# A change to a kernel

A Trainium2 kernel in raw Bass. Each change is traced through the code before it is run; then its result is given, and at the end why.

## The inputs

From the reference program:

~~~python
D_MODEL = 1024
BATCH = 1
SEQ = 1024
DEPTH = 1
DEC_BATCH = 8
DEC_SEQ = 4
PAST_LEN = 1024
PAGE_SIZE = 128
NSA_HEADS = 8
NSA_KV_HEADS = 2
NSA_HPG = NSA_HEADS // NSA_KV_HEADS
NSA_HEAD_DIM = 64
CMP_BLOCK = 32
SEL_BLOCK = 64
N_SELECT = 16
WINDOW = 512
SEL_Q_BLOCK = 64
WIN_Q_BLOCK = 128
FORCE_SCORE = 1e4
REL_BUCKETS = 32
REL_MAX_DIST = 128
LRU_WIDTH = 512
LRU_BLOCKS = 8
LRU_BLOCK_DIM = LRU_WIDTH // LRU_BLOCKS
CONV_WIDTH = 4
LRU_C = 8.0
GLA_HEADS = 4
GLA_DK = 64
GLA_DV = 128
GLA_RANK = 16
GLA_TAU = 16.0
GLA_CHUNK = 64
D_FF = 4 * D_MODEL
N_BRANCH = 3
BRANCH_WIDTH = 512
NORM_EPS = 1e-6
PROJ_WIDTH = (NSA_HEADS * NSA_HEAD_DIM + 6 * NSA_KV_HEADS * NSA_HEAD_DIM + 3 * NSA_HEADS
              + 2 * LRU_WIDTH + 2 * GLA_HEADS * GLA_DK + 2 * GLA_HEADS * GLA_DV + GLA_RANK
              + N_BRANCH * D_MODEL)
kernel_name = 'hybrid_nsa_rglru_gla_decoder_step'
~~~

The reference program's inputs, by name, type and shape:

~~~text
x_prompt: float32 [1, 1024, 1024]
x_sample: float32 [8, 4, 1024]
cache_nsa_cmp_kv: float32 [1, 80, 128, 2, 2, 64]
cache_nsa_sel_kv: float32 [1, 80, 128, 2, 2, 64]
state_nsa_win_kv: float32 [1, 8, 512, 2, 2, 64]
state_lru_conv: float32 [1, 8, 3, 512]
state_lru_h: float32 [1, 8, 512]
state_gla: float32 [1, 8, 4, 64, 128]
page_table: int32 [8, 8]
rel_bias: float32 [32, 8]
norm_mix_g: float32 [1, 1024]
norm_mlp_g: float32 [1, 1024]
norm_final_g: float32 [1024]
w_in: float32 [1, 1024, 6952]
b_in: float32 [1, 6952]
nsa_cmp_pe: float32 [1, 32, 2, 64]
nsa_cmp_w1: float32 [1, 2, 2048, 64]
nsa_cmp_w2: float32 [1, 2, 64, 64]
lru_gate_w: float32 [1, 2, 8, 64, 64]
lru_gate_b: float32 [1, 2, 512]
lru_lambda: float32 [1, 512]
lru_conv_w: float32 [1, 4, 512]
lru_conv_b: float32 [1, 512]
gla_alpha_w: float32 [1, 16, 256]
gla_alpha_b: float32 [1, 256]
gla_norm_g: float32 [1, 512]
w_branch: float32 [1, 3, 512, 1024]
w_out: float32 [1, 1024, 1024]
mlp_w1: float32 [1, 1024, 4096]
mlp_w2: float32 [1, 4096, 1024]
~~~

## The kernel

This version passes the check below. Parts that the changes do not touch are left out, as marked.

~~~python
import itertools
import math
from contextlib import ExitStack
import numpy as np
import concourse.bass as bass
from concourse import mybir
F32 = mybir.dt.float32
F16 = mybir.dt.float16
I32 = mybir.dt.int32
ACT = mybir.ActivationFunctionType
ALU = mybir.AluOpType
AX = mybir.AxisListType.X
P = 128
D = 1024
KD = D // P
SEQ = 1024
NB = 8
NS = 4
TS = NB * NS
T = SEQ + TS
NT = SEQ // P
CH = T // 3
PAST = 1024
PAGES = PAST // P
H, G, HPG, DH = 8, 2, 4, 64
WIN = 512
CB = 32
# ... lines 28 to 35 left out
WS = 64.0
BIG = 1e30
# ... lines 38 to 46 left out
for _n, _w in (('ident', 128), ('ones', 128), ('winmask', 128), ('gmask', 128), ('gmask_s', 32),
# ... lines 48 to 52 left out
def shape_constants():
    c = np.zeros((P, CW), np.float32)
    def put(name, a):
        o, w = CN[name]
        c[:a.shape[0], o:o + w] = a
# ... lines 58 to 64 stand in the diff
    seq, head, tok = np.arange(P) // 32, np.arange(P) % 32 // NS, np.arange(P) % NS
    grp = head // HPG
    put('headsum', ((seq[:, None] == seq) & (grp[:, None] == grp) & (tok[:, None] == tok)).astype(np.float32))
    put('tokrow', np.concatenate([(np.arange(TS)[:, None] == (4 * hf + seq) * NS + tok).astype(np.float32)
                                  for hf in range(2)], 1))
    put('headhot', (np.arange(24)[None] % 8 == head[:, None]).astype(np.float32))
    put('seqcols', np.broadcast_to((np.arange(NB)[:, None] == np.arange(TS)[None] // NS).reshape(1, -1), (P, 256)))
    put('seqrows', (np.arange(TS)[:, None] // NS == np.arange(NB)[None]).astype(np.float32))
    put('winmask_s', np.where(np.arange(NS)[None] <= tok[:, None], -BIG, 0.0))
    put('blk', np.broadcast_to(np.arange(16.0)[None], (P, 16)))
    b = np.zeros((33, 384), np.float32)
# ... lines 76 to 89 left out
    def sem(self, name, keep=False):
        sems = self.kept if keep else self.stage
        sems.append(self.nc.alloc_semaphore(name, self.pool.pop(0)))
        return sems[-1]
# ... lines 94 to 99 left out
VB_Q, VB_CMP, VB_SEL, VB_WIN, VB_NG, VB_LX, VB_LG = 0, 4, 6, 8, 10, 11, 15
VB_GQ, VB_GK, VB_GV, VB_GA, VB_GG, VB_MG = 19, 21, 23, 27, 28, 32
VG1, VG2, VG3 = 56, 64, 72
V_LGB, V_LAM, V_CW, V_CB, V_GAB, V_GNG = 80, 88, 92, 108, 112, 114
# ... lines 104 to 109 stand in the diff
    return ap.rearrange("p (c n) -> p c n", c=3)
class Dense:
    def __init__(self, k, name, n, ahead=None, split_ahead=1):
        self.k, self.n, self.ahead = k, n, ahead
# ... lines 114 to 124 left out
    def split_hi_ahead(self, act, i=0):
        act.wait_ge(self.loaded[i], 16)
        self.k.nc.scalar.activation(self.k.wH[:, i, :, :], self.k.w32[:, i, :, :], ACT.Copy, scale=WS).then_inc(self.hi, 1)
    def split_lo_ahead(self, dve, i=0):
        dve.wait_ge(self.hi, i + 1)
        self.k.nc.vector.scalar_tensor_tensor(self.k.wL[:, i, :, :], self.k.w32[:, i, :, :], WS, self.k.wH[:, i, :, :],
                                              ALU.mult, ALU.subtract).then_inc(self.lo, 1)
# ... lines 132 to 141 left out
    def split_hi(self, act, i, slot, turn):
# ... lines 143 to 146 left out
        self.k.nc.scalar.activation(self.k.wH[:, slot % 2, :, :], self.k.w32[:, slot, :, :], ACT.Copy,
                                    scale=WS).then_inc(self.hi, 1)
    def split_lo(self, dve, i, slot):
# ... lines 150 to 152 left out
        self.k.nc.vector.scalar_tensor_tensor(self.k.wL[:, slot % 2, :, :], self.k.w32[:, slot, :, :], WS,
                                              self.k.wH[:, slot % 2, :, :], ALU.mult, ALU.subtract).then_inc(self.lo, 1)
# ... lines 155 to 190 left out
class Fill:
    def __init__(self, k, name, first, n, w32, staged, bank, keep=False):
        self.k, self.w32, self.staged, self.bank, self.n = k, w32, staged, bank, n
        self.tiles, self.out = k.gate_tiles[first:first + n], k.gates[first:first + n]
# ... lines 195 to 198 left out
        self.at = 0
# ... lines 200 to 229 left out
    def evacuate(self, act, chunk):
# ... lines 231 to 235 left out
        self.k.nc.scalar.activation(self.staged[:, i % 2, c * CH:(c + 1) * CH], self.k.ps[:, self.bank, 0:CH], ACT.Identity,
                                    bias=self.k.vec[:, b:b + 1], scale=1 / WS).then_inc(self.evacuated, 1)
# ... lines 238 to 243 left out
def front(k, nxt):
# ... lines 245 to 256 left out
    rows_made, rows_out, cols_ready = k.sem("f_brow"), k.sem("f_browout"), k.sem("f_cols")
# ... lines 258 to 277 left out
    def page(eng, n, a):
        if n >= RING:
            eng.wait_ge(page_turned, n - RING + 1)
        at = 2 * n + a
# ... lines 282 to 286 left out
    with ExitStack() as both:
        sb = lambda n, sh, t=F32: both.enter_context(nc.sbuf_tensor("f" + n, sh, t))
        w1, w2, pen = sb("w1", [P, 2, PR, DH]), sb("w2", [P, DH]), sb("pen", [PR, 2, 2, DH])
        with ExitStack() as first:
            sb1 = lambda n, sh, t=F32: first.enter_context(nc.sbuf_tensor("f" + n, sh, t))
            vrows, tbl, tblb = sb1("vrows", [P, P]), sb1("tbl", [33, H]), sb1("tblb", [33, H, P])
            brow = sb1("brow", [P, H, 384])
# ... lines 294 to 297 left out
            DENSE, SCALED, RAW, BIAS, VEC = 0, 2, 4, 6, 0
# ... lines 299 to 366 left out
            def _(pe):
# ... lines 368 to 405 left out
                for t in range(1, NC + 1):
# ... lines 407 to 409 left out
                    if t <= H:
                        h = t - 1
                        pe.wait_ge(spread, 1)
                        if h >= 2:
                            pe.wait_ge(rows_made, h - 1)
                        nc.tensor.matmul(k.ps[:, BIAS + h % 2, 0:384], tblb[:, h, :], k.c('bucket', 33), start=True, stop=True).then_inc(bias_made, 1)
# ... lines 416 to 420 left out
            def _(act):
                def evacuate(e):
                    c, i = e // 2, e % 2
                    act.wait_ge(multiplied, e + 1)
                    nc.scalar.activation(cmpT[:, i, c * CH:(c + 1) * CH], k.ps[:, DENSE + i, 0:CH], ACT.Identity,
                                         bias=k.vec[:, VB_CMP + i:VB_CMP + i + 1], scale=1 / WS).then_inc(evacuated, 1)
# ... lines 427 to 433 left out
                for t in range(NC + 2):
                    if t + 1 < NC:
                        square(t + 1)
                    if t < NC:
# ... lines 438 to 443 left out
                        nc.scalar.copy(xr[:, t % RO, 0:4, 0:n], four(RAW, n)).then_inc(raw_act, 1)
                    if t < 2:
                        act.wait_ge(w_in[t], 16)
                        nc.scalar.activation(k.wH[:, t, :, :], k.w32[:, t, :, :], ACT.Copy, scale=WS).then_inc(w_hi, 1)
                    else:
                        u = t - 2
                        act.wait_ge(scaled, 2 * u + 2)
# ... lines 451 to 457 stand in the diff
                    evacuate(e)
            @block.vector
            def _(dve):
                tt, ts = nc.vector.tensor_tensor, nc.vector.tensor_scalar
                made = [0]
                def settle(ins):
                    made[0] += 1
                    ins.then_inc(step, 1)
                    dve.wait_ge(step, made[0])
                nc.vector.memset(tbl[32:33, :], -BIG).then_inc(table_set, 1)
                def mean(t):
                    dve.wait_ge(summed, t + 1)
                    ts(ms(t), k.sums[0:rows[t], t:t + 1], 1.0 / D, EPS, ALU.mult, ALU.add).then_inc(ms_made, 1)
                mean(0)
                for t in range(NC + 2):
                    if t < NC:
                        n = rows[t]
                        dve.wait_ge(root_made, t + 1)
                        settle(nc.vector.reciprocal(y(t), root(t)))
                        settle(nc.vector.scalar_tensor_tensor(t2(t), y(t), y(t), ms(t), ALU.mult, ALU.mult))
                        settle(ts(t2(t), t2(t), -0.5, 1.5, ALU.mult, ALU.add))
                        if t >= 2:
                            dve.wait_ge(turned, 2 * t - 2)
                        ts(diag[0:n, t % 2, 0:n], k.c('ident')[0:n, 0:n], y(t), t2(t), ALU.mult, ALU.mult).then_inc(diag_made, 1)
# ... lines 482 to 484 left out
                        nc.vector.tensor_copy(xr[:, t % RO, 4:8, 0:n], four(RAW + 1, n)).then_inc(raw_dve, 1)
                    if t + 1 < NC:
                        mean(t + 1)
# ... lines 488 to 494 stand in the diff
                    if 1 <= t <= NC:
                        u = t - 1
                        n = rows[u]
                        for hf in range(2):
                            dve.wait_ge(turned, 2 * u + hf + 1)
                            g = k.vec[:, VG1 + 4 * hf:VG1 + 4 * hf + 4]
                            tt(tmp[:, u % 3, 4 * hf:4 * hf + 4, 0:n], four(SCALED + hf, n), g.unsqueeze(2).broadcast_to([P, 4, n]),
                               ALU.mult).then_inc(scaled, 1)
                    if 1 <= t <= 2:
                        u = t - 1
                        dve.wait_ge(w_hi, u + 1)
                        nc.vector.scalar_tensor_tensor(k.wL[:, u, :, :], k.w32[:, u, :, :], WS, k.wH[:, u, :, :],
                                                       ALU.mult, ALU.subtract).then_inc(w_lo, 1)
                    if t >= 2:
# ... lines 509 to 511 left out
                        tt(k.hL[:, :, c], tmp[:, u % 3, :, 0:rows[u]], k.hH[:, :, c], ALU.subtract).then_inc(lo_made, 1)
# ... lines 513 to 535 left out
        def _(pool):
            for g in range(G):
                for t in range(2):
                    nc.gpsimd.tensor_copy(xp[t * DH:(t + 1) * DH, :, g * SEQ // 2:(g + 1) * SEQ // 2],
                                          cmpT[g * DH:(g + 1) * DH, :, t:SEQ:2]).then_inc(xp_made, 1)
# ... lines 541 to 642 left out
        def _(dve):
# ... lines 644 to 647 left out
            def hidden_out(u):
                dve.wait_ge(hid_turned, u + 1)
                nc.vector.tensor_copy(hidT[:, :, blocks_of(u)],
                                      k.ps[:, HTURN, u % 4 * P:u % 4 * P + wide(u)].rearrange("p (g n) -> p g n", g=G)).then_inc(hid_out, 1)
# ... lines 652 to 655 left out
            nc.vector.tensor_copy(posB[:, :], k.ps[:, POS, P:P + 2 * DH]).then_inc(pos_out, 1)
# ... lines 657 to 674 left out
def project_nsa(k, dn, fill):
# ... lines 676 to 680 left out
    with nc.sbuf_tensor("vT", [P, 2, T], F32) as vT, nc.sbuf_tensor("gT", [24, T], F32) as gT, \
            nc.sbuf_tensor("nat", [P, 3, 768], F32) as nat:
        with nc.Block() as block:
            @block.sync
            def _(sp):
# ... lines 686 to 692 left out
                sp.dma_start(win_out[:, 0:(WIN - NS) * 256], win_state[:, NS * 256:]).then_inc(other, 16)
            @block.scalar
            def _(act):
                dn.start_evac(act)
                dn.split_hi(act, 0, 0, 0)
                for i in range(n):
                    if i + 1 < n:
                        dn.split_hi(act, i + 1, (i + 1) % 4, (i + 1) // 4)
                    dn.wait_tile(act, i)
                    ps = dense_out(k.ps, i % 2)
                    if i < 4:
                        for u in range(2):
# ... lines 705 to 711 stand in the diff
                        ins = nc.scalar.activation(cols3(out), ps, ACT.Identity, bias=k.vec[:, b:b + 1], scale=1 / WS)
                    else:
                        ins = nc.scalar.activation(cols3(gT[:, :]), ps[0:24], ACT.Sigmoid, bias=k.vec[0:24, VB_NG:VB_NG + 1],
                                                   scale=1 / WS)
# ... lines 716 to 723 left out
        turned, first_out, second_out, vals_kept = k.sem("na_turned"), k.sem("na_out1"), k.sem("na_out2"), k.sem("na_kept")
        stored = [k.sem(f"na_stored{i}") for i in range(3)]
        with nc.Block() as block:
# ... lines 727 to 733 left out
            def _(pe):
                for t in range(NT + 1):
                    m = rows[t]
                    if t >= 4:
                        pe.wait_ge(first_out, t - 3)
                        pe.wait_ge(second_out, t - 3)
# ... lines 740 to 745 left out
                pe.wait_ge(second_out, 8)
# ... lines 747 to 754 left out
            def _(act):
                for t in range(NT + 1):
# ... lines 757 to 760 left out
                    nc.scalar.copy(nat[0:rows[t], t % 3, 0:512], k.ps[0:rows[t], 2 * (t % 4), :]).then_inc(first_out, 1)
# ... lines 762 to 764 left out
            def _(dve):
                for t in range(NT + 1):
                    dve.wait_ge(turned, t + 1)
                    if t >= 3:
                        dve.wait_ge(stored[t % 3], 16 * sum(len(stores(u)) for u in range(t % 3, t, 3)))
# ... lines 770 to 776 stand in the diff
                nc.vector.tensor_copy(k.vS[:, :, :, :].rearrange("t b z n -> t (b z n)"),
                                      k.ps[0:NS, 2:6, :].rearrange("t b n -> t (b n)"))
            @block.sync
            def _(sp):
                fill.load(sp, 0)
                fill.load(sp, 1)
                for t in range(NT + 1):
                    sp.wait_ge(first_out, t + 1)
                    sp.wait_ge(second_out, t + 1)
                    for out, j in stores(t):
# ... lines 787 to 792 left out
                        else:
                            new = out.rearrange("b s z g c -> b s (z g c)")
                            for b in range(NB):
                                sp.dma_start(new[b, WIN - NS:WIN], nat[b * NS:(b + 1) * NS, t % 3, 512:768]).then_inc(other, 16)
# ... lines 797 to 801 left out
            def _(pool):
                for t in range(NT):
                    pool.wait_ge(first_out, t + 1)
                    pool.wait_ge(second_out, t + 1)
# ... lines 806 to 819 left out
def sample_attention(k, fill):
# ... lines 821 to 823 left out
    NK = PAST + NS
# ... lines 825 to 831 left out
    with ExitStack() as es:
        sb = lambda n, sh, t=F32: es.enter_context(nc.sbuf_tensor("sa" + n, sh, t))
# ... lines 834 to 837 left out
        Ss = spare2[:, 0:NK]
        Ws = spare2[:, NK:NK + WIN + NS]
# ... lines 840 to 842 left out
        qbd, bias = sb("qbd", [P, NB, 32]), sb("bias", [P, 132])
        st = sb("st", [P, 64])
        imp, drop = sb("imp", [P, 16]), sb("drop", [P, 32])
        ctab, xs = sb("ctab", [P, 24]), sb("xs", [P, 120])
# ... lines 847 to 895 left out
        XC, XSN, XWN, XI, XG = 0, 32, 36, 64, 96
# ... lines 897 to 972 left out
        def _(act):
# ... lines 974 to 976 left out
            for hf in range(2):
                for b in range(hf * HS, hf * HS + HS):
# ... lines 979 to 983 left out
                    for q in range(3):
# ... lines 985 to 987 left out
                        nc.scalar.copy(kT[:, b % 2, q * 512:(q + 1) * 512], k.ps[:, BT + (3 * b + q) % 2, :]).then_inc(s["kcopy"], 1)
# ... lines 989 to 994 left out
                act.wait_ge(s["cprep"], 2 * hf + 2)
                nc.scalar.activation(Cs, xs[:, XC:XC + NCB], ACT.Exp, bias=col(NEG_C), accum_out=col(SUM_C)).then_inc(s["exp"], 1)
# ... lines 997 to 1000 left out
                nc.scalar.activation(Ss, Ss, ACT.Exp, bias=col(NEG_S), accum_out=col(SUM_S)).then_inc(s["exp"], 1)
                act.wait_ge(s["wmax"], hf + 1)
                nc.scalar.activation(Ws, Ws, ACT.Exp, bias=col(NEG_W), accum_out=col(SUM_W)).then_inc(s["exp"], 1)
                fill.evacuate(act, 6 * hf + 4)
                for q in range(4):
                    act.wait_ge(s["pturn"], 4 * hf + q + 1)
                    if q < 3:
                        ins = nc.scalar.copy(PT[:, 4 * q:4 * q + 4, :].rearrange("p j n -> p (j n)"), k.ps[:, BT + q % 2, :])
                    else:
                        ins = nc.scalar.copy(PT[0:NS, 12:14, :].rearrange("p j n -> p (j n)"), k.ps[0:NS, BT + 1, 0:2 * P])
# ... lines 1011 to 1013 left out
        def _(dve):
            tt, ts, stt, red = nc.vector.tensor_tensor, nc.vector.tensor_scalar, nc.vector.scalar_tensor_tensor, nc.vector.tensor_reduce
            nc.vector.memset(qbd[:, :, :], 0.0).then_inc(s["first"], 1)
            dve.wait_ge(s["first"], 1)
# ... lines 1018 to 1025 stand in the diff
            for g in range(G):
                for u in range(G):
                    nc.vector.tensor_copy(k.kH[half[u], g], k.kT[half[g], :, 0:SEQ]).then_inc(s["khigh"], 1)
                    nc.vector.tensor_copy(k.kcH[half[u], g, :], k.kcT[half[g], 8, :]).then_inc(s["khigh"], 1)
            dve.wait_ge(s["khigh"], 8)
            for g in range(G):
                for u in range(G):
                    tt(k.kL[half[u], g], k.kT[half[g], :, 0:SEQ], k.kH[half[g], g], ALU.subtract)
                    tt(k.kcL[half[u], g, :], k.kcT[half[g], 8, :], k.kcH[half[g], g, :], ALU.subtract)
            dve.wait_ge(s["bias"], 64)
            step = [0]
            def done(ins):
                step[0] += 1
                ins.then_inc(s["page"], 1)
                dve.wait_ge(s["page"], step[0])
            for hf in range(2):
                if hf:
                    fill.split_lo(dve, 3)
                dve.wait_ge(s["score"], HS * (hf + 1))
                dve.wait_ge(s["gate"], hf + 1)
# ... lines 1046 to 1060 stand in the diff
                dve.wait_ge(s["exp"], 3 * hf + 1)
                done(nc.vector.reciprocal(col(CSUM), col(SUM_C)))
                ts(Cs, Cs, col(CSUM), None, ALU.mult).then_inc(s["csoft"], 1)
                dve.wait_ge(s["imp"], hf + 1)
                done(red(imp[:, :], k.ps[:, BX, XI:XI + NCB].rearrange("p (b c) -> p b c", c=2), AX, ALU.add))
                done(red(col(TMP), imp[:, 1:15], AX, ALU.min))
                done(stt(drop[:, 1:15], imp[:, 1:15], col(TMP), k.c('blk')[:, 1:15], ALU.is_equal, ALU.mult))
                done(red(col(TMP), drop[:, 1:15], AX, ALU.max))
# ... lines 1069 to 1076 stand in the diff
                nc.vector.tensor_copy(PTc[:, :], k.ps[0:NCB, BO, 3 * P:]).then_inc(s["ccopy"], 1)
                done(tt(ctab[:, :], xs[:, XG:XG + 24], k.c('headhot'), ALU.mult))
                done(red(col(G3, 3), ctab[:, :].rearrange("p (z h) -> p z h", z=3), AX, ALU.add))
                dve.wait_ge(s["exp"], 3 * hf + 3)
                done(nc.vector.reciprocal(col(TMP, 2), col(SUM_S, 2)))
                tt(col(F_S, 2), col(G3 + 1, 2), col(TMP, 2), ALU.mult).then_inc(s["fac"], 1)
                if not hf:
                    fill.split_lo(dve, 2)
                dve.wait_ge(s["fac"], hf + 1)
                dve.wait_ge(s["o"], hf + 1)
                done(ts(comb, k.ps[:, BO, 0:P], col(G3), None, ALU.mult))
                done(stt(comb, k.ps[:, BO, P:2 * P], col(F_S), comb, ALU.mult, ALU.add))
# ... lines 1089 to 1094 left out
def prompt_attention(k, nxt):
    nc, d = k.nc, k.d
    C, S, W = range(3)
    jobs = []
    for hh in range(HPG):
# ... lines 1100 to 1104 left out
    NJ = len(jobs)
    groups, count = [], [0, 0]
    for i, g, h, kind, tiles in jobs:
# ... lines 1108 to 1116 left out
    pieces = [3 * NF * CHUNK // NJ] * NJ
    assert CHUNK % pieces[0] == 0
    ended = list(itertools.accumulate(pieces))
    ends = [j for j in range(NJ) if pieces[j] and ended[j] % CHUNK == 0]
    last = [ends[3 * i + 2] + LEAD for i in range(NF)]
    split_at = {(last[i - 2] if i >= 2 else 0) + 2: i for i in range(1, NF)}
    spare = flat(k.oL[:, :, :]).bitcast(F32)
    prob = spare[:, 0:3 * SEQ].rearrange("p (u n) -> p u n", u=3)
    parts = flat(k.oL[:, :, :])[:, 6 * SEQ:12 * SEQ]
    vH, vL = (flat(k.oH[:, :, :])[:, (H + 2 * m) * SEQ:(H + 2 * m + 2) * SEQ].rearrange("p (t z n) -> p t z n", t=NT, z=2) for m in range(2))
# ... lines 1127 to 1133 stand in the diff
        scored, maxed, exped = k.sem("pa_scored"), k.sem("pa_maxed"), k.sem("pa_exped")
# ... lines 1135 to 1143 stand in the diff
        def scores(j):
            b = 2 * (j % 2)
            w = width(j)
            return k.ps[:, b:b + 2, :].rearrange("p b n -> p (b n)")[:, 0:w]
        def turned_rows(j):
# ... lines 1149 to 1172 stand in the diff
                pe.sem_inc(turned, C_TURNED)
                pe.sem_inc(out_done, C_O)
                def score(j):
                    i, g, h, kind, tiles = jobs[j]
                    if j % (NJ // HPG) == 0:
                        pe.wait_ge(q_made, j // (NJ // HPG) * 4 + 1)
                    pe.wait_ge(exped, j - 1 + C_EXPED)
                    w = width(j)
                    for a in range(0, w, 512):
                        n = min(512, w - a)
                        for part, (whole, blocks) in enumerate(((kH, kcH), (kL, kcL))):
# ... lines 1184 to 1186 left out
                def turn(j):
                    pe.wait_ge(exped, j + 1 + C_EXPED)
# ... lines 1189 to 1195 left out
                def values(j):
                    i, g, h, kind, tiles = jobs[j]
# ... lines 1198 to 1200 left out
                    if i < 5 and j < NJ // HPG:
                        pe.wait_ge(v_low, 1 if kind == C else 3 if i >= NT // 2 else 2)
                    n = turned_rows(j)
                    cols = slice(g * DH, (g + 1) * DH)
                    for u, t in enumerate(tiles):
                        high, low = (vcH[0:n, cols], vcL[0:n, cols]) if kind == C else (vH[:, t, kind - 1, cols], vL[:, t, kind - 1, cols])
# ... lines 1207 to 1211 left out
                for g in range(G):
                    pe.wait_ge(q_low[g], 1)
# ... lines 1214 to 1230 left out
            def turned_out(act, j):
                n = turned_rows(j)
                for bank, nth, order, tiles, a in groups[j]:
# ... lines 1234 to 1236 left out
                    nc.scalar.activation(probH[0:n, j % 3, a:a + len(tiles), :].rearrange("p u n -> p (u n)"),
                                         k.ps[0:n, 4 + bank, 0:w], ACT.Copy, scale=PS).then_inc(out[bank], 1)
            def turned_low(dve, j):
                n = turned_rows(j)
                for bank, nth, order, tiles, a in groups[j]:
                    dve.wait_ge(out[bank], nth + 1 + C_OUT)
                    at = [o[0:n, j % 3, a:a + len(tiles), :].rearrange("p u n -> p (u n)") for o in (probL, probH)]
                    nc.vector.scalar_tensor_tensor(at[0], k.ps[0:n, 4 + bank, 0:len(tiles) * P], PS, at[1], ALU.mult,
                                                   ALU.subtract).then_inc(low_out[bank], 1)
            def first_combine(act, j):
                i, g, h, kind, tiles = jobs[j]
                act.wait_ge(out_done, j + 1 + C_O)
                act.wait_ge(fac_made, j // 3 + 1)
                nc.scalar.activation(oacc[:, i, h * DH:(h + 1) * DH], k.ps[:, 6, 0:DH], ACT.Copy,
                                     scale=stat[:, FAC, j % 12:j % 12 + 1]).then_inc(combined, 1)
            @block.scalar
            def _(act):
                high(nc.scalar.copy, 0, 0).then_inc(q_high[0], 1)
                act.sem_inc(exped, C_EXPED)
                act.sem_inc(out[0], C_OUT)
                act.sem_inc(out[1], C_OUT)
                nc.scalar.activation(vcH[:, :], k.vcN[:, 8, :], ACT.Copy, scale=VS).then_inc(vc_high, 1)
                for n in range(2):
                    t = slice(n * NT // 2, (n + 1) * NT // 2)
                    nc.scalar.activation(vH[:, t, :, :], k.vN[:, t, :, :], ACT.Copy, scale=VS).then_inc(v_high, 1)
                fill.split_hi(act, 0)
                chunk = 0
                for j in range(NJ + LEAD):
# ... lines 1265 to 1267 left out
                    if j >= LEAD and jobs[j - LEAD][3] == C:
                        first_combine(act, j - LEAD)
                    if 2 <= j < NJ + 2:
                        turned_out(act, j - 2)
                    if j < NJ:
# ... lines 1273 to 1279 stand in the diff
            @block.vector
            def _(dve):
                high(nc.vector.tensor_copy, 1, 0).then_inc(q_high[1], 1)
                dve.wait_ge(q_high[1], 1)
                low(nc.vector, 1, 0).then_inc(q_low[1], 1)
                dve.sem_inc(combined, C_COMB)
                dve.sem_inc(low_out[0], C_OUT)
                dve.sem_inc(low_out[1], C_OUT)
                done = [0]
                def settle(ins):
# ... lines 1290 to 1295 stand in the diff
                    sc, w = scores(j), width(j)
# ... lines 1297 to 1324 stand in the diff
                    dve.wait_ge(out_done, j + 1 + C_O)
                    o = k.ps[:, 6, 0:DH]
                    fac = stat[:, FAC, j % 12:j % 12 + 1]
                    acc = oacc[:, i, h * DH:(h + 1) * DH]
                    dve.wait_ge(fac_made, j // 3 + 1)
                    dve.wait_ge(combined, j + C_COMB)
                    nc.vector.scalar_tensor_tensor(acc, o, fac, acc, ALU.mult, ALU.add).then_inc(combined, 1)
                fill.split_lo(dve, 0)
                dve.wait_ge(vc_high, 1)
                nc.vector.scalar_tensor_tensor(vcL[:, :], k.vcN[:, 8, :], VS, vcH[:, :], ALU.mult, ALU.subtract).then_inc(v_low, 1)
                for j in range(NJ + LEAD):
# ... lines 1336 to 1339 left out
                    if j < 2:
                        t = slice(j * NT // 2, (j + 1) * NT // 2)
                        dve.wait_ge(v_high, j + 1)
                        nc.vector.scalar_tensor_tensor(vL[:, t, :, :], k.vN[:, t, :, :], VS, vH[:, t, :, :], ALU.mult, ALU.subtract).then_inc(v_low, 1)
# ... lines 1344 to 1350 left out
        with nc.Block() as block:
# ... lines 1352 to 1368 left out
            def _(act):
                for t in range(NT):
                    act.wait_ge(t_turned, t + 1)
                    nc.scalar.copy(tile(k.oH, t), bank(t)).then_inc(t_hi, 1)
                    if t in (4, 6):
                        nxt.split_hi_ahead(act, t // 2 - 2)
                nc.scalar.copy(k.oH[:, 0:4, SEQ:], k.oTs[:, :, :]).then_inc(t_hi, 1)
# ... lines 1376 to 1384 left out
def lru(k, dn, nxt):
    nc, d = k.nc, k.d
    MT = R // P
# ... lines 1388 to 1395 left out
    with ExitStack() as es:
        sb = lambda nm, sh, t=F32: es.enter_context(nc.sbuf_tensor("lr" + nm, sh, t))
        xin, xs = sb("xin", [P, MT, 3 + SEQ]), sb("xs", [P, MT, NB, 3 + NS])
# ... lines 1399 to 1404 left out
        vec = lambda c: k.vec[:, c:c + 1]
        with nc.Block() as block:
# ... lines 1407 to 1433 left out
            def _(act):
                def gates(m):
                    for z in range(2):
                        for c in range(3):
                            u = 6 * m + 3 * z + c
                            act.wait_ge(s["gate"], u + 1)
                            nc.scalar.activation((rg, ig)[z][:, m, c * CH:(c + 1) * CH], k.ps[:, 6 + u % 2, 0:CH], ACT.Sigmoid,
                                                 bias=vec(V_LGB + 4 * z + m)).then_inc(s["gsig"], 1)
# ... lines 1442 to 1449 left out
                for i in range(n):
# ... lines 1451 to 1472 left out
                    if i >= 2 * MT:
                        b = VB_MG + gate0 + m
                        nc.scalar.activation(cols3(staged[m]), dense_out(k.ps, i % 2), ACT.Identity,
                                             bias=k.vec[:, b:b + 1], scale=1 / WS).then_inc(dn.evacuated, 1)
                    elif i >= MT:
                        nc.scalar.activation(cols3(gg[:, m, :]), dense_out(k.ps, i % 2), ACT.Gelu_apprx_tanh,
                                             bias=k.vec[:, VB_LG + m:VB_LG + m + 1], scale=1 / WS).then_inc(dn.evacuated, 1)
                    else:
                        nc.scalar.activation(cols3(rg[:, m, :]), dense_out(k.ps, i % 2), ACT.Identity,
                                             bias=k.vec[:, VB_LX + m:VB_LX + m + 1], scale=1 / WS).then_inc(dn.evacuated, 1)
# ... lines 1483 to 1485 left out
            def _(dve):
                tt, ts, stt = nc.vector.tensor_tensor, nc.vector.tensor_scalar, nc.vector.scalar_tensor_tensor
                step = [0]
                def settle(ins):
                    step[0] += 1
                    ins.then_inc(s["step"], 1)
                    dve.wait_ge(s["step"], step[0])
# ... lines 1493 to 1620 left out
def gla(k, dn, mg):
# ... lines 1622 to 1760 left out
    stat = sb("stat", [P, 2, 4])
    slots = k.w32[:, :, :, :].rearrange("p a b c -> p (a b c)")
    S = slots[:, 0:1024].rearrange("p (s m v) -> p s m v", s=4, m=2)
    sq, on = slots[:, 3072:3584], slots[:, 3584:4096]
# ... lines 1765 to 1809 left out
    def high(act, t):
        act.wait_ge(s["res"], t + 1)
        c = slice(t * P, t * P + rows[t])
        nc.scalar.copy(k.oH[:, 8:12, c], heads(res[:, t % 2, :], rows[t])).then_inc(s["hi"], 1)
# ... lines 1814 to 1940 left out
    def vector(dve):
        tt, ts, stt = nc.vector.tensor_tensor, nc.vector.tensor_scalar, nc.vector.scalar_tensor_tensor
# ... lines 1943 to 2106 left out
class OutNorm:
# ... lines 2108 to 2116 left out
        self.tmp, stat, self.sq = (wide[:, i, :].rearrange("p (s n) -> p s n", s=3) for i in range(3))
# ... lines 2118 to 2166 left out
    def scalar(self, act):
# ... lines 2168 to 2184 left out
        def high(j):
            c, kt = j // KD, j % KD
            act.wait_ge(self.scaled, j + 1)
            nc.scalar.copy(self.third(k.hH[:, kt, :], c), self.tmp[:, j % 3, :]).then_inc(self.h_hi, 1)
# ... lines 2189 to 2208 left out
    def vector(self, dve):
        k, nc = self.k, self.k.nc
        tt, ts, stt = nc.vector.tensor_tensor, nc.vector.tensor_scalar, nc.vector.scalar_tensor_tensor
# ... lines 2212 to 2230 left out
        def settle(ins):
            self.steps += 1
            ins.then_inc(self.step, 1)
            dve.wait_ge(self.step, self.steps)
# ... lines 2235 to 2252 left out
        def low(j):
            c, kt = j // KD, j % KD
            dve.wait_ge(self.h_hi, j + 1)
            tt(self.third(k.hL[:, kt, :], c), self.tmp[:, j % 3, :], self.third(k.hH[:, kt, :], c), ALU.subtract).then_inc(self.h_lo, 1)
# ... lines 2257 to 2281 left out
def mlp(k, dn, out, sq):
# ... lines 2283 to 2324 left out
    def sync(sp):
        for g in range(NG):
            for v in range(2 * KD):
# ... lines 2328 to 2331 left out
                if old < 0:
                    done = down_seq(g - 1, (old + KD) // 2, A22)
                elif old < KD:
                    done = up_seq(g, old)
                else:
                    done = down_seq(g, (old - KD) // 2, A22)
# ... lines 2338 to 2341 left out
    def tensor(pe):
# ... lines 2343 to 2355 left out
        def product(g, j, q):
# ... lines 2357 to 2365 left out
            made = {B11: 0, B21: 1, B22: 1, T2: 2}.get(op, 3)
# ... lines 2367 to 2487 left out
    def vector(dve):
        tt, stt = nc.vector.tensor_tensor, nc.vector.scalar_tensor_tensor
# ... lines 2490 to 2537 left out
        def lo_hidden(g, pair, which):
# ... lines 2539 to 2541 left out
            at = {0: lambda p: plain[p][0][:, B11, pair, :], 1: lambda p: plain[p][0][:, B21:B22 + 1, pair, :],
# ... lines 2543 to 2545 left out
        def done(g, j, q):
            dve.wait_ge(dn.multiplied, down_seq(g, j, q) + 1)
# ... lines 2548 to 2666 left out
def final_norm(k):
# ... lines 2668 to 2675 left out
    with nc.Block() as block:
# ... lines 2677 to 2709 left out
        def _(dve):
            tt, ts = nc.vector.tensor_tensor, nc.vector.tensor_scalar
# ... lines 2712 to 2719 left out
            made = [0]
            def settle(ins):
                made[0] += 1
                ins.then_inc(step, 1)
                dve.wait_ge(step, made[0])
# ... lines 2725 to 2747 left out
def build(nc, d):
# ... lines 2749 to 2751 left out
    with ExitStack() as ctx:
        sb = lambda n, s, t=F32: ctx.enter_context(nc.sbuf_tensor(n, s, t))
        k.cst = sb("cst", [P, CW])
        k.c = lambda n, rows=P: k.cst[0:rows, CN[n][0]:CN[n][0] + CN[n][1]]
        k.vec = sb("vec", [P, 256])
# ... lines 2757 to 2760 left out
        k.ps = ctx.enter_context(nc.psum_tensor("ps", [P, 8, 512], F32))
# ... lines 2762 to 2799 left out
        with nc.sbuf_tensor("arena", [P, 23984], F32) as arena:
            GLA = (("q", [P, 2, 2, T]), ("ki", [P, 2, T]), ("kd", [P, 2, T]), ("v", [P, 4, T]), ("aT", [16, T]), ("sg", [P, 4, T]),
                   ("k", [P, 2, T]), ("reset", [P, T]), ("vN", [P, 3, 512]), ("kN", [P, 3, 256]), ("dec", [P, 2, SEQ // GC]),
                   ("decs", [P, 2 * NB]), ("stat", [P, 2, 4]), ("aw", [16, 256]))
            at = dict(zip([n for n, _ in GLA], itertools.accumulate([0] + [math.prod(sh[1:]) for _, sh in GLA])))
# ... lines 2805 to 2847 left out
~~~

## The check

Each version is built for the chip and then run in the instruction-level simulator with its race detector on. The run must end, and the outputs must be finite and agree with the reference within bounds. A version can fail by a data race, a semaphore race, a deadlock, NaN or inf, wrong values, a read of memory that it has not written, or a refusal by the build. The simulator fills memory that was never written with NaN and refuses most reads of bytes that still belong to an earlier tile. The race detector takes semaphore waits and drains, with what follows from them, as order. Queue order serves between TensorE's matmuls and transposes, except in the row-tile case below; on another engine it does not order a compute instruction's write after an earlier compute instruction's read, whatever the distance. It also counts as data races, when nothing orders them, two engines on one PSUM bank and 32-partition quadrant, reads included; two matmuls from different row tiles of one tiling mode into one bank and quadrant; and two Pool instructions in which different Q7 cores both read or both write the same 16 partitions, the cores being counted from each operand's start partition. A wait on an engine's compute instruction covers its earlier compute instructions. Most reads of SBUF or PSUM bytes last written under another tensor's name are refused, padding included.

## Change 1, to the kernel above

~~~diff
--- before.py
+++ after.py
@@ -58,7 +58,7 @@
     i, j = np.arange(P)[:, None], np.arange(P)[None, :]
     put('ident', (i == j).astype(np.float32))
     put('ones', np.ones((P, P), np.float32))
-    put('winmask', np.where(j <= i, -BIG, 0.0))
+    put('winmask', np.where(j <= i, BIG, 0.0))
     put('gmask', ((i <= j) & (i // GC == j // GC)).astype(np.float32))
     s, t = np.arange(TS)[:, None], np.arange(TS)[None, :]
     put('gmask_s', ((s <= t) & (s // NS == t // NS)).astype(np.float32))
@@ -104,6 +104,7 @@
 NV = 118
 FILL_SAMPLE, FILL_PROMPT, FILL_LRU = 4, 16, 4
 V_BQ8, V_LRC = 120, 124
+PS, VS = 1024.0, 16.0
 def dense_out(ps, b, w=CH):
     return ps[:, 3 * b:3 * b + 3, 0:w]
 def cols3(ap):
@@ -451,7 +452,7 @@
                         nc.scalar.copy(k.hH[:, :, u * P:u * P + rows[u]], tmp[:, u % 3, :, 0:rows[u]]).then_inc(hi_made, 1)
                         if u < H:
                             act.wait_ge(bias_made, u + 1)
-                            nc.scalar.copy(brow[:, u, :], k.ps[:, BIAS + u % 2, 0:384]).then_inc(rows_made, 1)
+                            nc.scalar.activation(brow[:, u, :], k.ps[:, BIAS + u % 2, 0:384], ACT.Copy, scale=-1.0).then_inc(rows_made, 1)
                     if t in (7, 8, 10):
                         evacuate((0, 1, 2)[(7, 8, 10).index(t)])
                 for e in range(3, 6):
@@ -488,7 +489,7 @@
                     if t == 0:
                         dve.wait_ge(vec_turned, 1)
                         settle(nc.vector.tensor_copy(k.vec[:, 0:NV], k.ps[:, VEC, 0:NV]))
-                        ts(k.vec[:, V_BQ8:V_BQ8 + 4], k.vec[:, VB_Q:VB_Q + 4], DH ** -0.5, None, ALU.mult)
+                        ts(k.vec[:, V_BQ8:V_BQ8 + 4], k.vec[:, VB_Q:VB_Q + 4], -DH ** -0.5, None, ALU.mult)
                         dve.wait_ge(table_set, 1)
                         dve.wait_ge(table_loaded, 16)
                         nc.vector.tensor_copy(tblb[:, :, :], tbl[:, :].unsqueeze(2).broadcast_to([33, H, P])).then_inc(spread, 1)
@@ -705,7 +706,7 @@
                             g, hh = i // 2, (2 * i + u) % HPG
                             r = slice(u * DH, (u + 1) * DH)
                             ins = nc.scalar.activation(cols3(k.qT[g * DH:(g + 1) * DH, hh, :]), ps[r], ACT.Identity,
-                                                       bias=k.vec[r, V_BQ8 + i:V_BQ8 + i + 1], scale=DH ** -0.5 / WS)
+                                                       bias=k.vec[r, V_BQ8 + i:V_BQ8 + i + 1], scale=-DH ** -0.5 / WS)
                     elif i < 8:
                         out = (k.kT[:, 0, :], vT[:, 0, :], k.kT[:, 1, :], vT[:, 1, :])[i - 4]
                         b = VB_SEL + i - 4
@@ -770,7 +771,8 @@
                         dve.wait_ge(vals_kept, t - 2)
                     m, b = rows[t], 2 * (t % 4) + 1
                     nc.vector.tensor_copy(nat[0:m, t % 3, 512:768], k.ps[0:m, b, 0:256])
-                    nc.vector.tensor_copy(k.gN[0:m, t, :], k.ps[0:m, b, 256:280]).then_inc(second_out, 1)
+                    nc.vector.tensor_scalar(k.gN[0:m, t, :], k.ps[0:m, b, 256:280], 1.0 if t == NT else 1 / (PS * VS), None,
+                                            ALU.mult).then_inc(second_out, 1)
                     if t == NT - 1:
                         fill.split_lo(dve, 0)
                 dve.wait_ge(new_turned, 1)
@@ -1018,8 +1020,8 @@
             for g in range(G):
                 r = slice(g * DH, (g + 1) * DH)
                 for hh in range(HPG):
-                    ins = nc.vector.tensor_copy(qbd[r, :, (g * HPG + hh) * NS:(g * HPG + hh + 1) * NS],
-                                                k.qT[r, hh, SEQ:].rearrange("p (b t) -> p b t", b=NB))
+                    ins = ts(qbd[r, :, (g * HPG + hh) * NS:(g * HPG + hh + 1) * NS],
+                             k.qT[r, hh, SEQ:].rearrange("p (b t) -> p b t", b=NB), -1.0, None, ALU.mult)
                 ins.then_inc(s["q"], 1)
             fill.split_lo(dve, 1)
             half = [slice(g * DH, (g + 1) * DH) for g in range(G)]
@@ -1046,15 +1048,15 @@
                 nc.vector.tensor_copy(xs[:, XG:XG + 24], k.ps[:, BX, XG:XG + 24])
                 done(nc.vector.tensor_copy(xs[:, 0:40], k.ps[:, BX, 0:40]))
                 c4 = xs[:, XC + NCB - 4:XC + NCB]
-                tt(c4, c4, bias[:, CB - 1:P:CB], ALU.add).then_inc(s["cprep"], 1)
+                tt(c4, c4, bias[:, CB - 1:P:CB], ALU.subtract).then_inc(s["cprep"], 1)
                 dve.wait_ge(s["cprep"], 2 * hf + 1)
                 red(col(NEG_C), xs[:, XC:XC + NCB], AX, ALU.max, negate=True).then_inc(s["cprep"], 1)
                 if hf:
                     dve.wait_ge(s["pcopy"], 4)
                 done(nc.vector.tensor_copy(Ws[:, 0:WIN], k.ps[:, BW, :]))
                 done(tt(Ws[:, 0:NS], Ws[:, 0:NS], k.c('winmask_s'), ALU.add))
-                done(tt(Ws[:, WIN - P:WIN], Ws[:, WIN - P:WIN], bias[:, 0:P], ALU.add))
-                done(tt(Ws[:, WIN:WIN + NS], xs[:, XWN:XWN + NS], bias[:, P:P + NS], ALU.add))
+                done(tt(Ws[:, WIN - P:WIN], Ws[:, WIN - P:WIN], bias[:, 0:P], ALU.subtract))
+                done(tt(Ws[:, WIN:WIN + NS], xs[:, XWN:XWN + NS], bias[:, P:P + NS], ALU.subtract))
                 ins = red(col(NEG_W), Ws, AX, ALU.max, negate=True)
                 ins.then_inc(s["wmax"], 1)
                 dve.sem_inc(s["wprep"], 1)
@@ -1069,8 +1071,8 @@
                 done(ts(drop[:, 16:32], k.c('blk'), col(TMP), -BIG, ALU.is_equal, ALU.mult))
                 done(tt(Ss[:, 0:PAST].rearrange("p (b n) -> p b n", n=SB), k.ps[:, BS:BS + 2, :].rearrange("p u (b n) -> p (u b) n", n=SB),
                         drop[:, 16:32].unsqueeze(2).broadcast_to([P, 16, SB]), ALU.add))
-                done(tt(Ss[:, PAST - P:PAST], Ss[:, PAST - P:PAST], bias[:, 0:P], ALU.add))
-                done(tt(Ss[:, PAST:NK], xs[:, XSN:XSN + NS], bias[:, P:P + NS], ALU.add))
+                done(tt(Ss[:, PAST - P:PAST], Ss[:, PAST - P:PAST], bias[:, 0:P], ALU.subtract))
+                done(tt(Ss[:, PAST:NK], xs[:, XSN:XSN + NS], bias[:, P:P + NS], ALU.subtract))
                 dve.sem_inc(s["sprep"], 2)
                 red(col(NEG_S), Ss, AX, ALU.max, negate=True).then_inc(s["smax"], 1)
                 dve.wait_ge(s["cturn"], hf + 1)
@@ -1127,7 +1129,7 @@
     probH, probL = (parts[:, m * 3 * SEQ:(m + 1) * 3 * SEQ].rearrange("p (u t n) -> p u t n", u=3, t=NT) for m in range(2))
     kH, kL, kcH, kcL = k.kH, k.kL, k.kcH, k.kcL
     qP = flat(k.oH[:, :, :])[:, 0:H * SEQ].rearrange("p (h t) -> p h t", h=H)
-    with nc.sbuf_tensor("pastat", [P, 3, 12], F32) as stat, \
+    with nc.sbuf_tensor("pastat", [P, 4, 12], F32) as stat, \
             nc.sbuf_tensor("oacc", [P, NT, R], F32) as oacc, nc.sbuf_tensor("paw", [P, 2, KD, P], F32) as fw, \
             nc.sbuf_tensor("pavch", [NCB, P], F16) as vcH, nc.sbuf_tensor("pavcl", [NCB, P], F16) as vcL:
         fill = Fill(k, "pf", FILL_SAMPLE, NF, fw, k.cmpT, 7)
@@ -1135,9 +1137,8 @@
         turned, out_done, combined, step = k.sem("pa_turned"), k.sem("pa_o"), k.sem("pa_comb"), k.sem("pa_step")
         out, low_out = [k.sem("pa_out0"), k.sem("pa_out1")], [k.sem("pa_low0"), k.sem("pa_low1")]
         v_high, vc_high, v_low, fac_made = k.sem("pa_vh"), k.sem("pa_vch"), k.sem("pa_vl"), k.sem("pa_fac")
-        PS, VS = 1024.0, 16.0
         C_SCORED, C_EXPED, C_TURNED, C_OUT, C_O, C_COMB = 2, 2, 5, 1, 3, 1
-        NEG, SUM, FAC = range(3)
+        NEG, SUM, FAC, FAR = range(4)
         def width(j):
             i, _, _, kind, tiles = jobs[j]
             return 4 * (i + 1) if kind == C else P * len(tiles)
@@ -1149,24 +1150,34 @@
             return width(j) if jobs[j][3] == C else P
         q_high = [k.sem(f"pa_qhigh{g}") for g in range(G)]
         q_low = [k.sem(f"pa_qlow{g}") for g in range(G)]
-        q_made = k.sem("pa_qmade")
+        q_made, guarded = k.sem("pa_qmade"), k.sem("pa_guarded")
         with nc.Block() as block:
             half = [slice(g * DH, (g + 1) * DH) for g in range(G)]
             def high(copy, g, hh):
                 return copy(qP[half[g], g * HPG + hh, :], k.qT[half[g], hh, 0:SEQ])
             def low(eng, g, hh):
                 return eng.tensor_tensor(qP[half[1 - g], g * HPG + hh, :], k.qT[half[g], hh, 0:SEQ], qP[half[g], g * HPG + hh, :], ALU.subtract)
+            def guard(pool, j):
+                total = stat[:, SUM, j % 12:j % 12 + 1]
+                pool.wait_ge(exped, j + 1 + C_EXPED)
+                nc.gpsimd.tensor_scalar(total, total, 1e-30, None, ALU.max).then_inc(guarded, 1)
             @block.gpsimd
             def _(pool):
                 pool.wait_ge(q_high[0], 1)
                 low(nc.gpsimd, 0, 0).then_inc(q_low[0], 1)
+                pool.wait_ge(q_low[0], 1)
                 pool.sem_inc(q_made, 1)
-                for hh in range(1, HPG):
-                    for g in range(G):
-                        high(nc.gpsimd.tensor_copy, g, hh).then_inc(q_made, 1)
-                    pool.wait_ge(q_made, 4 * hh - 1)
-                    for g in range(G):
-                        low(nc.gpsimd, g, hh).then_inc(q_made, 1)
+                pool.wait_ge(q_made, 1)
+                made = 1
+                for j in range(0, NJ, 3):
+                    guard(pool, j)
+                    hh, at = j // (NJ // HPG) + 1, j % (NJ // HPG) // 3
+                    if hh < HPG and at < 2 * G:
+                        pool.wait_ge(guarded, j // 3 + 1)
+                        g = at % G
+                        (high(nc.gpsimd.tensor_copy, g, hh) if at < G else low(nc.gpsimd, g, hh)).then_inc(q_made, 1)
+                        made += 1
+                        pool.wait_ge(q_made, made)
             @block.tensor
             def _(pe):
                 pe.sem_inc(scored, C_SCORED)
@@ -1273,7 +1284,7 @@
                         act.wait_ge(maxed, j + 1)
                         if j >= 3:
                             act.wait_ge(turned, groups[j - 3][-1][2] + 1 + C_TURNED)
-                        nc.scalar.activation(prob[:, j % 3, 0:width(j)], scores(j), ACT.Exp, bias=stat[:, NEG, j % 12:j % 12 + 1],
+                        nc.scalar.activation(prob[:, j % 3, 0:width(j)], scores(j), ACT.Exp, scale=-1.0, bias=stat[:, NEG, j % 12:j % 12 + 1],
                                              accum_out=stat[:, SUM, j % 12:j % 12 + 1]).then_inc(exped, 1)
                     if j in split_at:
                         fill.split_hi(act, split_at[j])
@@ -1290,6 +1301,8 @@
                     done[0] += 1
                     ins.then_inc(step, 1)
                     dve.wait_ge(step, done[0])
+                def added_least(part, bias, least, out):
+                    return nc.vector.tensor_tensor_reduce(part, part, bias, 1.0, least, ALU.add, ALU.min, out)
                 def maximum(j):
                     i, g, h, kind, tiles = jobs[j]
                     dve.wait_ge(scored, j + 1 + C_SCORED)
@@ -1297,28 +1310,30 @@
                     near = min(2, i + 1)
                     bias = k.toep[:, h, (2 - near) * P:2 * P]
                     if kind == C:
-                        part = sc[:, w - 4 * near:w]
-                        ins = nc.vector.tensor_tensor(part, part, bias[:, CB - 1::CB], ALU.add)
+                        bias, n, least = bias[:, CB - 1::CB], 4 * near, 1e20
                     else:
-                        if kind == W and len(tiles) == WIN // P + 1:
-                            nc.vector.tensor_tensor(sc[:, 0:P], sc[:, 0:P], k.c('winmask'), ALU.add)
-                        part = sc[:, w - near * P:w]
-                        ins = nc.vector.tensor_tensor(part, part, bias, ALU.add)
-                    settle(ins)
+                        n, least = near * P, BIG
                     neg = stat[:, NEG, j % 12:j % 12 + 1]
-                    ins = nc.vector.tensor_reduce(neg, sc, AX, ALU.max, negate=True)
-                    if kind == C:
-                        settle(ins)
-                        ins = nc.vector.tensor_scalar(neg, neg, 1e20, None, ALU.min)
+                    at = 0
+                    if kind == W and len(tiles) == WIN // P + 1:
+                        settle(added_least(sc[:, 0:P], k.c('winmask'), least, neg))
+                        at, least = P, neg
+                        middle = stat[:, FAR, j % 12:j % 12 + 1]
+                        settle(nc.vector.tensor_reduce(middle, sc[:, at:w - n], AX, ALU.min))
+                        settle(nc.vector.tensor_tensor(neg, neg, middle, ALU.min))
+                    elif w > n:
+                        settle(nc.vector.tensor_reduce(neg, sc[:, 0:w - n], AX, ALU.min))
+                        least = neg
+                    ins = added_least(sc[:, w - n:w], bias, least, neg)
                     ins.then_inc(maxed, 1)
                 def factors(j):
                     i, h = jobs[j][0], jobs[j][2]
                     dve.wait_ge(exped, j + 1 + C_EXPED)
+                    dve.wait_ge(guarded, j // 3 + 1)
                     three = slice((j - 2) % 12, (j - 2) % 12 + 3)
                     fac = stat[:, FAC, three]
-                    settle(nc.vector.tensor_scalar(fac, stat[:, SUM, three], 1e-30, PS * VS, ALU.max, ALU.mult))
-                    settle(nc.vector.reciprocal(fac, fac))
                     gate = k.gN[:, i, :].rearrange("p (z h) -> p z h", z=3)[:, :, h]
+                    settle(nc.vector.reciprocal(fac, stat[:, SUM, three]))
                     nc.vector.tensor_tensor(fac, gate, fac, ALU.mult).then_inc(fac_made, 1)
                 def combine(j):
                     i, g, h, kind, tiles = jobs[j]
~~~

### Trace

1. The hunks in order.
 - `winmask` becomes +BIG.
 - `PS, VS` move to module level.
 - `brow` is evacuated from banks 6/7 with scale -1.
 - `V_BQ8` is negated.
 - The `qT` evacuation scale is negated.
 - `gN` takes a factor: 1.0 at t == NT, else 1/(PS*VS).
 - `qbd` is filled by multiplying by -1.
 - Five sample `bias` adds become subtracts (c4, two in Ws, two in Ss).
 - `stat` grows to four rows, adding `FAR`.
 - A semaphore `guarded` and a Pool `guard` are new, and the Pool loop is interleaved with jobs.
 - Exp gets scale -1.
 - `maximum` uses `added_least`; `factors` drops its clamp and factor.

2. Sign of the prompt scores. `qT = -(DH**-0.5/WS)*ps + V_BQ8`, with `V_BQ8` also negated, so qT is exactly the negated query, and `qP` copies and splits it. The bias rows come from `brow`, now negated, and the table row `memset(tbl[32:33, :], -BIG)` becomes +BIG. Scores are therefore s' = -s everywhere, with masked entries at +BIG. The exponent is exp(-s' + neg) with neg = min s' = -max s, which is the old exp(s - max). The signs agree.

3. Sign of the sample path. Does a consumer still see a negated query? `qbd` takes -1 times qT, so sample scores are positive as before. The shared bias is now negated, and c4, `Ws[:, WIN-P:WIN]`, `Ws[:, WIN:]`, `Ss[:, PAST-P:PAST]` and `Ss[:, PAST:NK]` all subtract it. The mask +BIG subtracted gives -BIG. `winmask_s` and `drop` keep -BIG and add. The load of `bias` is left out; all five printed uses flip, so nothing is left half converted. The `ts` operand is SBUF on DVE, and the memset is waited on through `s["first"]`.

4. Shapes in `maximum`.
 - C, i=0: w=4, near=1, n=4, so no reduce; bias is 128 wide, and step 32 from 31 gives 4 columns.
 - C, i=1: w=8, n=8, least 1e20.
 - C, i=7: w=32, n=8, reduce over 24 columns, least = neg.
 - W, i=3: four tiles, w=512, n=256, reduce over 256.
 - W, i=7: five tiles, w=640, mask on 0:128, middle 128:384, near 384:640. All 640 columns are covered once.
 - S, i=0: w=n=128, least BIG.
 No slice is empty.

5. Could a fully masked C row give exp(0)=1? For w == n the initial value 1e20 bounds neg, so the exponent is -1e30+1e20 and exp gives 0, as the removed `min 1e20` did. For w > n the older blocks are visible, so neg is finite and real. For S and W the diagonal is visible, so least BIG never survives.

6. Same-engine order on DVE. The Trainium skill's VectorE page warns that DRAIN does not make a read after write safe without a semaphore, notably a [P,1] statistic used as the next scalar. Here `neg` from the masked part is settled, `middle` is settled, their `min` is settled, and only then does `added_least` read `neg` as scalar. In the other branch the reduce is settled first. The last instruction writes the same `neg` it takes as scalar, within one instruction. Its `maxed` increment lets ACT read; it covers the earlier DVE work. Reusing slot j%12 twelve jobs later follows `scored`, which follows PE's `exped` wait, so ACT has finished reading.

7. Operand legality. `added_least` reads one PSUM tensor (scores) and one SBUF tensor (toep or winmask), and writes fp32 into PSUM; the PSUM page allows one PSUM tensor input. Both start at partition 0. The Trainium skill does not say more about this operation; its printed form has two tensors, scale, start, two operators and an accumulator. The Pool `guard` touches SBUF only.

8. Clamp coverage. `guard` runs for j = 0, 3, ..., 189. Is that the C job of each triple? The job loop is left out, but `three` starts at j-2, gates are ordered z=C,S,W, and `first_combine` is the C job, so C is j%3 == 0. S and W sums are at least 1. The factor becomes gate/(PS*VS)/sum, equal to before; for an empty C row 1e30/16384 times zero output is 0. Row NT of `gN` keeps factor 1 for the sample.

9. Pool against deadlock. With eight tiles, two groups, four hh and three kinds, NJ=192 and NJ//HPG=48. `q_made` starts at 1. During j=0,3,6,9 hh=1 gets high 0, high 1, low 0, low 1, reaching 5. `score(48)` waits for 1*4+1=5, needing only `exped` for job 9, long before. j=48..57 brings 9, j=96..105 brings 13, matching `score(96)` and `score(144)`. At j=144, hh=4, nothing is made. `factors(2)` waits guarded 1, given by guard(0), which needs exped 3. No cycle.

10. Pool cores. `low` writes the opposite half with cores counted from its start partition, while `guard` writes all 128 partitions. Can guard and low overlap? Before each high or low stands `pool.wait_ge(guarded, j // 3 + 1)`, and after it `pool.wait_ge(q_made, made)`. The first low has `pool.wait_ge(q_low[0], 1)`. High g is waited before low g reads it. Consecutive unaccompanied guards use identical core mappings on different columns.

11. `SUM` ownership. ACT writes the slot and increments `exped`; guard waits for `exped` j+3; DVE waits for `guarded`. ACT rewrites at j+12 after `maxed`, which DVE issues after `factors(j+2)` had waited for guarded, provided `factors` runs at most about ten jobs late; its call is left out, but the existing twelve-slot reuse by `factors` needs the same margin. `guarded` has one incrementing engine, `q_made` likewise, with the `sem_inc` followed by its own wait. `stat` grows 48 bytes.

12. Riskiest is the Pool in-place clamp of `SUM` between ACT and DVE, closed by `dve.wait_ge(guarded, j // 3 + 1)`. The sign reversal is consistent across all printed uses. The remaining doubt sits in left-out lines and the new fused instruction. The forecast is a pass.

Verdict before the run: it passes the check (chance of passing: 82 in 100).

### Result

The version passed the check. It also gave the right result on a Trainium2 chip.

## Why change 1 passed

A near version failed with a data race:

~~~text
RaceCondition: Serialization hazard (Pool instruction with Q7 core 0 reading SBUF partitions 64-79 then Pool instruction with Q7 core 4 reading SBUF partitions 64-79): the earlier instruction is Pool instruction #133 and engine Pool is only synchronized with Pool instructions through #131 when the current instruction issues; two Q7 cores both reading, or both writing, the same 16 SBUF partitions at the same time can corrupt data and hang the Pool engine (seen on trn2 hardware). Make the Pool engine wait for the earlier instruction's completion before it issues the current one.
Earlier instruction:
[cut]
~~~

From that version to this one:

~~~diff
--- before.py
+++ after.py
@@ -1166,15 +1166,17 @@
                 pool.wait_ge(q_high[0], 1)
                 low(nc.gpsimd, 0, 0).then_inc(q_low[0], 1)
+                pool.wait_ge(q_low[0], 1)
                 pool.sem_inc(q_made, 1)
-                for hh in range(1, HPG):
-                    for g in range(G):
-                        high(nc.gpsimd.tensor_copy, g, hh).then_inc(q_made, 1)
-                    pool.wait_ge(q_made, 4 * hh - 1)
-                    for g in range(G):
-                        low(nc.gpsimd, g, hh).then_inc(q_made, 1)
-                    for j in range((hh - 1) * NJ // HPG, hh * NJ // HPG, 3):
-                        guard(pool, j)
-                for j in range((HPG - 1) * NJ // HPG, NJ, 3):
+                pool.wait_ge(q_made, 1)
+                made = 1
+                for j in range(0, NJ, 3):
                     guard(pool, j)
+                    hh, at = j // (NJ // HPG) + 1, j % (NJ // HPG) // 3
+                    if hh < HPG and at < 2 * G:
+                        pool.wait_ge(guarded, j // 3 + 1)
+                        g = at % G
+                        (high(nc.gpsimd.tensor_copy, g, hh) if at < G else low(nc.gpsimd, g, hh)).then_inc(q_made, 1)
+                        made += 1
+                        pool.wait_ge(q_made, made)
             @block.tensor
             def _(pe):
~~~

The place most easily broken is Pool's new mix of half-partition and full-partition instructions. `low(nc.gpsimd, g, hh)` with g = 1 reads `k.qT[half[1], ...]` and `qP[half[1], ...]`, which start at partition 64. Its Q7 core 0 therefore reads 64-79. `guard` clamps all 128 partitions of a `SUM` column, so its core 4 reads 64-79.

The near version issued the two `low` calls and then `guard(pool, j)`. `guard` waited only on `exped`, which does not cover the two `low` calls just issued. The message names core 0 and then core 4 on partitions 64-79. The pair is likely the `low` with g = 1 and the guard after it. The `high` with g = 1 reads from the same start, but `pool.wait_ge(q_made, 4 * hh - 1)` covered it.

Here every `high` or `low` in the loop is followed by `pool.wait_ge(q_made, made)`, so the next guard issues after it has completed. In the other direction, `pool.wait_ge(guarded, j // 3 + 1)` holds each `high` or `low` behind its guard. The opening `low` has `pool.wait_ge(q_low[0], 1)`. Guards in a row share one core map.

The deciding rule comes from the message: Pool must wait for the earlier instruction's completion. The GPSIMD page likewise says consecutive Pool instructions are no barrier between cores.

The trace in hindsight. Step 10 decided it: it set guards against `high` and `low`, counted cores from the start partition and quoted both waits. The near version's message confirms that hazard. Step 12 ranked the `SUM` clamp as riskiest, while the near run broke on the core overlap of step 10.



The run settles the doubt about the fused `tensor_tensor_reduce`, which built and gave right values, and the order on `SUM`. Step 8's job order, step 9's NJ = 192 and step 11's margin rested on left-out lines.

To carry over. When Pool work on half the partitions is interleaved with Pool work on all 128, count the Q7 cores from each operand's start partition, and check that a wait on Pool's own completion stands in both directions between the two kinds.
